# A change to a kernel

A Trainium2 kernel in Tile for eight cores. Each change is traced through the code before it is run; then its result is given, and at the end why.

## The inputs

From the reference program:

~~~python
D_MODEL = 4096
BATCH = 1
SEQ = 256
DEPTH = 2
N_EVEN = (DEPTH + 1) // 2
N_ODD = DEPTH // 2
EPS = 1e-6
ROPE_THETA = 500000.0
HEAD_DIM = 128
ROT_DIM = HEAD_DIM // 4
S5_WIDTH = D_MODEL // 4
S5_GROUP = 16
S5_GROUPS = S5_WIDTH // S5_GROUP
S5_STATE = 64
DIL_PATTERNS = ((128, 1), (512, 4), (2048, 16))
N_DIL = len(DIL_PATTERNS)
DIL_HEADS = D_MODEL // 512
DIL_WIDTH = DIL_HEADS * HEAD_DIM
EVEN_IN = 2 * S5_WIDTH + 3 * N_DIL * DIL_WIDTH + DIL_WIDTH
EVEN_MIX = S5_WIDTH + DIL_WIDTH
MLA_HEADS = D_MODEL // HEAD_DIM
MLA_NOPE = HEAD_DIM - ROT_DIM
MLA_V = HEAD_DIM
Q_RANK = 1536
KV_RANK = 512
IDX_HEADS = D_MODEL // 128
IDX_DIM = 128
IDX_TOPK_MAX = 256
Q_BLOCK = 128
C_WIDTH = MLA_HEADS * MLA_V
ODD_IN = Q_RANK + KV_RANK + ROT_DIM + IDX_DIM + IDX_HEADS + C_WIDTH
kernel_name = 'hybrid_s5_dilated_dsa_trunk'
~~~

The reference program's inputs, by name, type and shape, before any split over the cores:

~~~text
x: bfloat16 [1, 256, 4096]
even_norm: bfloat16 [1, 4096]
even_w_in: bfloat16 [1, 4096, 12288]
s5_lambda_re: bfloat16 [1, 64, 64]
s5_lambda_im: bfloat16 [1, 64, 64]
s5_log_step: bfloat16 [1, 64]
s5_b_re: bfloat16 [1, 64, 64, 16]
s5_b_im: bfloat16 [1, 64, 64, 16]
s5_c_re: bfloat16 [1, 64, 16, 64]
s5_c_im: bfloat16 [1, 64, 16, 64]
s5_d: bfloat16 [1, 1024]
s5_glu_w: bfloat16 [1, 1024, 1024]
s5_glu_b: bfloat16 [1, 1024]
even_w_out: bfloat16 [1, 2048, 4096]
odd_norm: bfloat16 [1, 4096]
odd_w_in: bfloat16 [1, 4096, 6336]
mla_q_norm: bfloat16 [1, 1536]
mla_kv_norm: bfloat16 [1, 512]
idx_k_norm: bfloat16 [1, 128]
mla_w_uq: bfloat16 [1, 1536, 4096]
mla_w_uk: bfloat16 [1, 512, 32, 96]
mla_w_uv: bfloat16 [1, 512, 32, 128]
idx_w_q: bfloat16 [1, 1536, 4096]
odd_w_out: bfloat16 [1, 4096, 4096]
final_norm: bfloat16 [4096]
~~~

## The kernel

This version passes the check below. Parts that the changes do not touch are left out, as marked.

~~~python
import math
import numpy as np
import ml_dtypes
import concourse.bass as bass
from concourse import mybir
F32 = mybir.dt.float32
BF = mybir.dt.bfloat16
F16 = mybir.dt.float16
I32 = mybir.dt.int32
ACT = mybir.ActivationFunctionType
OP = mybir.AluOpType
AX = mybir.AxisListType
GROUPS = [list(range(8))]
EPS = 1e-6
NEG = -1.0e30
# ... lines 16 to 39 left out
def _tables():
# ... lines 41 to 43 left out
    ropeT = np.concatenate([np.concatenate([cos.T, cos.T], 0), np.concatenate([-sin.T, sin.T], 0)], 1)
    ropeT = np.tile(ropeT, (4, 1))
    ropeN = np.concatenate([cos, cos, -sin, sin], 1)
    ropeN = ropeN.reshape(2, 128, 64).transpose(1, 0, 2).reshape(128, 128)
# ... lines 48 to 51 left out
    m0 = np.zeros((128, 3, 384), np.float32)
    for g in range(3):
        a = np.where(ms[g], 0.0, NEG)
        m0[:, g, :128] = a[:128, :128]
        m0[:, g, 128:] = a[128:, :]
    caus = np.where(d >= 0, 0.0, NEG).astype(np.float32)
    causq = np.zeros((8, 32, 256), np.float32)
# ... lines 59 to 65 stand in the diff
        for g in range(8):
            maskB[:, jt, g] = (p // 64 + 2 * jt) == g
    maskC = np.zeros((128, 8), np.float32)
    for c8 in range(8):
        maskC[:, c8] = (p // 16) == c8
    selT = np.zeros((128, 64), np.float32)
# ... lines 72 to 92 stand in the diff
    idf_d = nc.inline_tensor(np.concatenate([np.eye(128, dtype=np.float32), iotas], 1), name="c_idf")
    idb_d = nc.inline_tensor(np.eye(128, dtype=np.float32).astype(bf), name="c_idb")
    pid_a = nc.scalar.partition_id()
    pid_v = nc.vector.partition_id()
    pid_g = nc.gpsimd.partition_id()
    x_d = ins["x"][0]
    win = ins["even_w_in"][0].rearrange("(t p) n -> p t n", p=128)
    wodd_d = ins["odd_w_in"][0].rearrange("(t p) n -> p t n", p=128)
    V, S, G, T = nc.vector, nc.scalar, nc.gpsimd, nc.tensor
    def gather(dst, src, pattern="R p f -> S p R f", sizes=None, stream=None):
        with tc.collective(replica_groups=GROUPS, shared_outs=[dst], sems=1, stream=stream) as cc:
            (r,) = cc.sems
            inc = cc.remote_dma_broadcast_einops(dst, src, remote_sem=r, repeat=pattern, sizes=sizes)
            cc.wait_inc(r, inc, acquire=[dst])
# ... lines 107 to 109 left out
        tc.manual_schedule(engines={mybir.EngineType.PE, mybir.EngineType.SP}),
    ):
        def pmm(name):
            return PS.tile([128, 512], F32, name=name, tag="mm", bufs=2)
        def pt(name, dt=F32):
            return PS.tile([128, 512 if dt == F32 else 1024], dt, name=name, tag="t", bufs=6)
        idb = W.tile([128, 128], BF, name="idb")
        idf = W.tile([128, 384], F32, name="idf")
        ropeT = W.tile([128, 512], F32, name="ropeT")
        wodd = W.tile([128, 32, 280], BF, name="wodd", tag="wodd")
        wuk = W.tile([128, 4, 4, 128], BF, name="wuk")
        wuv = W.tile([128, 4, 512], BF, name="wuv")
        wglu = W.tile([128, 8, 128], BF, name="wglu", tag="wglu")
        xg = W.tile([128, 32, 512], BF, name="xg", tag="big")
        ones = W.tile([128, 128], F32, name="ones")
        V.memset(ones[:], 1.0)
        idh = W.tile([128, 128], F16, name="idh")
        def wblock(name):
            return W.tile([128, 32, 128], BF, name=name, tag="wst", bufs=3)
# ... lines 129 to 144 left out
        def load_q(ta, tb, nm):
            v = ins[nm][0].rearrange("(r i) n -> i r n", i=192)
            nc.sync.dma_start(out=ta, in_=v[:128])
            v2 = ins[nm][0].rearrange("(m z i) n -> z i m n", z=2, i=192)
            for z in range(2):
                nc.sync.dma_start(out=tb[z * 64 : (z + 1) * 64], in_=v2[z, 128:192])
# ... lines 151 to 163 left out
        pid_s = nc.sync.partition_id()
# ... lines 165 to 179 left out
        def after(i, j, cls=mybir.DependencyClass.Sync, reason=mybir.DependencyReason.DATA):
            tc.add_manual_dep(i.ins, j.ins.name, mybir.DependencyInfo(cls, reason), reason="order")
# ... lines 182 to 190 left out
        def rsqrt(dst, src, scale, refine=True):
# ... lines 192 to 196 left out
        def newton(r, v):
            V.tensor_mul(v, v, r)
            V.tensor_mul(v, v, r)
            V.tensor_scalar(v, v, -0.5, 1.5, OP.mult, OP.add)
            V.tensor_mul(r, r, v)
        def bcast_row(col, name, pool):
            dg = pool.tile([128, 2, 128], F32, name=name + "dg", tag="dg")
            for t in range(2):
                V.tensor_scalar(dg[:, t, :], idf[:, :128], col[:, t : t + 1], None, OP.mult)
            r = pt(name)
            T.matmul(r[:, :256], ones[:], dg[:].rearrange("p a b -> p (a b)"), start=True, stop=True)
            return r
        with tc.sbuf_pool(name="A", bufs=1) as A:
# ... lines 210 to 213 left out
            m0 = A.tile([128, 3, 384], BF, name="m0")
# ... lines 215 to 247 left out
            with (
                tc.collective(replica_groups=GROUPS, shared_outs=[*xrec, ssg[:]], sems=4) as cc,
                tc.manual_schedule(engines={mybir.EngineType.Activation, mybir.EngineType.DVE}),
            ):
# ... lines 252 to 264 left out
                for j in range(3):
                    xsent[:] = [V.tensor_copy(xsend[:, j, :], op_[:, j * 256 : (j + 1) * 256])]
                    cc.remote_dma_broadcast_einops(
                        xrec[j], xsend[:, j, :], remote_sem=cc.sems[j], repeat="R p f -> S p R f"
# ... lines 269 to 274 left out
                cc.remote_dma_broadcast_einops(ssg[:], sso[:], remote_sem=cc.sems[3], repeat="R p f -> S p R f")
# ... lines 276 to 303 left out
                for j in range(3):
                    cc.wait_inc(cc.sems[j], 16, acquire=[xrec[j]])
                cc.wait_inc(cc.sems[3], 16, acquire=[ssg[:]])
# ... lines 307 to 318 left out
            wiq = W.tile([128, 12, 512], BF, name="wiq", tag="wiq")
# ... lines 320 to 478 left out
                d = A.tile([128, 256], F32, name=kind + "T", tag=kind + "T", bufs=2)
                sw = A.tile([32, 256], F32, name="sw", tag="sw", bufs=2)
# ... lines 481 to 644 left out
            mixA = W.tile([128, 8, 512], BF, name="mixA", tag="mixA")
# ... lines 646 to 728 left out
            mixB = W.tile([128, 8, 512], BF, name="mixB", tag="mixB")
            gather(mixB[:], b2t[:])
        with tc.sbuf_pool(name="B", bufs=1) as B:
            x1g = B.tile([128, 4, 8, 512], BF, name="x1g", tag="x1g")
            x1T = B.tile([128, 4, 256], F32, name="x1T", tag="x1T")
            x1s = B.tile([128, 4, 512], BF, name="x1s", tag="x1s")
            x1n = B.tile([128, 2, 512], F32, name="x1n")
            bigB = W.tile([128, 16384], BF, name="bigB", tag="big")
            gw23 = bigB[:, :8192].rearrange("p (t n) -> p t n", t=32)
            gate_w += [gw23[:, :, :128], gw23[:, :, 128:]]
            def load_after(mm, dst, src):
                d = nc.sync.dma_start(out=dst, in_=src)
                tc.add_manual_dep(
                    d.ins,
                    mm.ins.name,
                    mybir.DependencyInfo(mybir.DependencyClass.Sync, mybir.DependencyReason.DATA),
                    reason="keep the exchange's bandwidth",
                )
            with tc.collective(replica_groups=GROUPS, shared_outs=[x1g[:]], sems=4) as cc:
                for nt in range(4):
                    ps = xps[nt]
# ... lines 750 to 763 left out
                    cc.remote_dma_broadcast_einops(
                        x1g[:, nt, :, :], x1s[:, nt, :], remote_sem=cc.sems[nt], repeat="R p f -> S p R f"
                    )
                for nt in range(4):
# ... lines 768 to 779 stand in the diff
            nc.scalar.dma_start(out=gki[:], in_=ins["idx_k_norm"].broadcast_to([128, 128]))
# ... lines 781 to 788 stand in the diff
                            x1g[:, nt, r, h * 256 + t * 128 : h * 256 + t * 128 + 128],
                            wodd[:, r * 4 + nt, : 280 - 68 * h],
                            start=(nt == 0 and r == 0 and h == 0),
                            stop=(nt == 3 and r == 7 and h == 1),
                        )
            inproj(0)
            oki_s = B.tile([128, 2, 20], F32, name="oki_s")
            okv_s = B.tile([128, 2, 68], F32, name="okv_s")
            sq = B.tile([128, 512], F32, name="sq")
# ... lines 798 to 806 left out
            xsa = B.tile([128, 8, 2], F32, name="xsa")
            gather(xsa[:], xs[:])
            V.tensor_reduce(xs[:], xsa[:].rearrange("p r t -> p t r"), axis=AX.X, op=OP.add)
            r1 = B.tile([128, 2], F32, name="r1")
# ... lines 811 to 847 stand in the diff
                        gate_w[nb][:, kt, :],
                        x1g[:, kt % 4, kt // 4, :256],
# ... lines 850 to 931 stand in the diff
                T.matmul(sp[:, :128], qi[:, :128], kidxT[:, :128], start=True, stop=True)
                T.matmul(sp[:, 128:384], qi[:, 128:], kidxT[:], start=True, stop=True)
                rl = B.tile([128, 384], F32, name="rl", tag="rl", bufs=2)
                S.activation(rl[:], sp[:, :384], ACT.Relu)
                V.scalar_tensor_tensor(
                    accs[:, 0, :128], rl[:, :128], wi4[:, 0, h : h + 1], accs[:, 0, :128], op0=OP.mult, op1=OP.add
                )
# ... lines 939 to 1036 stand in the diff
                T.matmul(sp[:, :128], qa[:, :128], ka[:, :128], start=True, stop=True)
                T.matmul(sp[:, 128:384], qa[:, 128:], ka[:], start=True, stop=True)
# ... lines 1039 to 1080 stand in the diff
                mx2 = B.tile([128, 2], F32, name="mx2", tag="mx2", bufs=4)
                for t in range(2):
                    sl = slice(0, 128) if t == 0 else slice(128, 384)
                    V.tensor_tensor_reduce(
                        sch[:, sl], sch[:, sl], mka[:, t, : 128 + 128 * t], 1.0, -3.0e38, OP.add, OP.max,
                        mx2[:, t : t + 1],
# ... lines 1087 to 1094 stand in the diff
                    S.activation(
                        sch[:, sl], sch[:, sl], ACT.Exp, bias=sm[h][0][:, t : t + 1], accum_out=ls2[:, t : t + 1]
                    )
                sm[h].append(ls2)
            def sm_b(h):
                sch, ls2 = scall[:, h, :], sm[h][1]
                pb = B.tile([128, 384], F16, name="pb", tag="pb", bufs=2)
                V.reciprocal(ls2[:], ls2[:])
                for t in range(2):
                    sl = slice(0, 128) if t == 0 else slice(128, 384)
                    V.tensor_scalar(pb[:, sl], sch[:, sl], ls2[:, t : t + 1], None, OP.mult)
                sm[h].append(pb)
            def sm_t(h):
                pp = PS.tile([128, 1024], F16, name="ppT", tag="t", bufs=6)
                for i in range(3):
                    T.transpose(pp[:, i * 128 : (i + 1) * 128], sm[h][2][:, i * 128 : (i + 1) * 128], idh[:])
                PTt = B.tile([128, 384], F16, name="PTt", tag="PTt", bufs=2)
                S.activation(PTt[:], pp[:, :384], ACT.Copy)
                sm[h].append(PTt)
            def sm_v(cc, h):
                op, PTt = pt("op"), sm[h][3]
                vh = vv[:, :, h * 128 : (h + 1) * 128]
                T.matmul(op[:, :128], vh[:, 0, :], PTt[:, :128], start=True, stop=True)
                T.matmul(op[:, 128:256], vh[:, 0, :], PTt[:, 128:256], start=True, stop=False)
                T.matmul(op[:, 128:256], vh[:, 1, :], PTt[:, 256:], start=False, stop=True)
                V.tensor_mul(og[:, h, :], op[:, :256], gsall[:, h, :])
# ... lines 1121 to 1163 stand in the diff
            def wout(i):
                t, c0, c1 = ((0, 0, 512), (1, 0, 256), (1, 256, 512))[i]
                for h in range(4):
                    for r in range(8):
                        T.matmul(
# ... lines 1169 to 1187 left out
            def finish(i):
                t, c0, c1 = ((0, 0, 512), (1, 0, 256), (1, 256, 512))[i]
                if i < 2:
                    src = (fsa0, fsa1.rearrange("p r f -> p (r f)"))[i]
# ... lines 1192 to 1199 left out
            with (
                tc.collective(replica_groups=GROUPS, shared_outs=[*oall, fsa[:]], sems=5) as cc,
                tc.manual_schedule(engines={mybir.EngineType.Activation, mybir.EngineType.DVE}),
            ):
                for i in range(3):
                    wout(i)
                    t, c0, c1 = ((0, 0, 512), (1, 0, 256), (1, 256, 512))[i]
                    x2 = x1n[:, t, c0:c1]
                    if i == 2:
                        cc.wait_inc(cc.sems[3], 16, acquire=[fsa0])
                        cc.wait_inc(cc.sems[0], 16, acquire=[oall[0]])
# ... lines 1211 to 1214 left out
                    if i < 2:
                        V.tensor_mul(ofin[:, t, c0:c1], x2, gfin[:, c0:c1])
                        cc.remote_dma_broadcast_einops(
                            oall[i], ofin[:, t, c0:c1], remote_sem=cc.sems[i], repeat="R p f -> S p R f"
                        )
                    S.activation(sq[:, : c1 - c0], x2, ACT.Square, accum_out=fs[:, i : i + 1])
                    if i == 0:
                        cc.remote_dma_broadcast_einops(
                            fsa0, fs[:, :1], remote_sem=cc.sems[3], repeat="R p f -> S p (R f)"
                        )
                    if i == 2:
                        V.tensor_mul(ofin[:, t, c0:c1], x2, gfin[:, c0:c1])
                        cc.remote_dma_broadcast_einops(
                            fsa1, fs[:, 1:3], remote_sem=cc.sems[4], repeat="R p f -> S p R f"
                        )
                        cc.remote_dma_broadcast_einops(
                            oall[i], ofin[:, t, c0:c1], remote_sem=cc.sems[i], repeat="R p f -> S p R f"
                        )
                cc.wait_inc(cc.sems[1], 16, acquire=[oall[1]])
                cc.wait_inc(cc.sems[4], 16, acquire=[fsa1])
                finish(1)
                cc.wait_inc(cc.sems[2], 16, acquire=[oall[2]])
# ... lines 1237 to 1239 left out
~~~

## The check

Each version is built for the chip and then run in the instruction-level simulator with its race detector on. The run must end, and the outputs must be finite and agree with the reference within bounds. A version can fail by a data race, a semaphore race, a deadlock, NaN or inf, wrong values, a read of memory that it has not written, or a refusal by the build. The simulator fills memory that was never written with NaN and refuses most reads of bytes that still belong to an earlier tile. Tile gives a tile its slot at its first write; tiles of one tag take their slots in the order in which the code first writes them, while other ready work may be reordered; a deadlock over slots is found when the kernel is built.

## Change 1, to the kernel above

~~~diff
--- before.py
+++ after.py
@@ -59,7 +59,6 @@
     for c in range(8):
         for t in range(2):
             causq[c, t * 16 : t * 16 + 16] = caus[t * 128 + 16 * c : t * 128 + 16 * c + 16]
-    caus1 = np.concatenate([caus[:128, :128], caus[128:, :]], 1)
     p = np.arange(128)
     maskB = np.zeros((128, 4, 8), np.float32)
     for jt in range(4):
@@ -72,21 +71,22 @@
     for t in range(2):
         for q in range(128):
             selT[q, t * 32 + t * 16 + q % 16] = 1.0
-    rown = np.zeros((8, 32, 1), np.float32)
-    rown[:, 16:] = NEG
-    for c in range(4, 8):
-        rown[c, :16] = NEG
+    rown = np.concatenate([causq, np.full((8, 32, 1), -3.3e38, np.float32)], 2)
+    for c in range(8):
+        for t in range(2):
+            if t == 1 or c >= 4:
+                rown[c, t * 16 : t * 16 + 16, :256] = NEG
+                rown[c, t * 16 : t * 16 + 16, 256] = -2e38
     causq = np.concatenate([causq, rown], 2)
-    return ropeT, ropeN, m0.reshape(128, -1), causq, caus1, maskB.reshape(128, -1), maskC, selT
+    return ropeT, ropeN, m0.reshape(128, -1), causq, maskB.reshape(128, -1), maskC, selT
 def kernel(tc, ins, outs):
     nc = tc.nc
     bf = ml_dtypes.bfloat16
-    ropeT_h, ropeN_h, m0_h, causq_h, caus1_h, maskB_h, maskC_h, selT_h = _tables()
+    ropeT_h, ropeN_h, m0_h, causq_h, maskB_h, maskC_h, selT_h = _tables()
     ropeT_d = nc.inline_tensor(ropeT_h, name="c_ropeT")
     ropeN_d = nc.inline_tensor(ropeN_h, name="c_ropeN")
     m0_d = nc.inline_tensor(m0_h.astype(bf), name="c_m0")
     causq_d = nc.inline_tensor(causq_h.astype(bf), name="c_causq")
-    caus1_d = nc.inline_tensor(caus1_h.astype(bf), name="c_caus1")
     maskBC_d = nc.inline_tensor(np.concatenate([maskB_h, maskC_h], 1).astype(bf), name="c_maskBC")
     selT_d = nc.inline_tensor(selT_h, name="c_selT")
     iotas = np.tile(np.arange(L, dtype=np.float32)[None], (128, 1))
@@ -768,12 +768,15 @@
                     cc.wait_inc(cc.sems[nt], 16, acquire=[x1g[:, nt, :, :]])
             ropeN = B.tile([128, 2, 64], F32, name="ropeN")
             nc.scalar.dma_start(out=ropeN[:].rearrange("p a b -> p (a b)"), in_=ropeN_d[:, :])
-            causq = B.tile([32, 257], BF, name="causq")
+            causq = B.tile([32, 513], BF, name="causq")
             nc.scalar.dma_start(
                 out=causq[:], in_=causq_d[bass.ds(pid_a, 1), :, :].rearrange("o p f -> (o p) f")
             )
-            caus1 = B.tile([128, 384], BF, name="caus1")
-            nc.scalar.dma_start(out=caus1[:], in_=caus1_d[:, :])
+            permh = B.tile([32, 32], F16, name="permh")
+            V.tensor_copy(permh[:, :16], idh[:32, 16:32])
+            V.tensor_copy(permh[:, 16:], idh[:32, :16])
+            rown = B.tile([32, 1], F32, name="rown")
+            V.tensor_copy(rown[:], causq[:, 512:])
             selT = B.tile([128, 64], F32, name="selT")
             nc.scalar.dma_start(out=selT[:], in_=selT_d[:, :])
             gki = B.tile([128, 128], BF, name="gki")
@@ -781,8 +784,8 @@
             gfin = B.tile([128, 512], BF, name="gfin")
             nc.scalar.dma_start(out=gfin[:], in_=ins["final_norm"][:].unsqueeze(0).broadcast_to([128, 512]))
             pin = [pmm("pin0"), pmm("pin1")]
-            def inproj(nt):
-                for t, r in [(t, r) for t in range(2) for r in range(8)]:
+            def inproj(nt, ts=range(2)):
+                for t, r in [(t, r) for t in ts for r in range(8)]:
                     for h in range(2):
                         T.matmul(
                             pin[t][:, : 280 - 68 * h],
@@ -811,37 +814,34 @@
             rsqrt(r1[:], xs[:], 1.0 / 4096)
             inproj(1)
             inproj(2)
-            probe = B.tile([128, 1], BF, name="probe")
-            pr = G.tensor_copy(probe[:], x1g[:, 3, 0, :1])
-            wuqa = W.tile([128, 12, 512], BF, name="wuqa", tag="t16")
-            load_after(pr, gw23, wodd_d[:, :, bass.ds(pid_s * 512 + 2240 + 256, 256)])
-            load_q(wuqa[:, :8, :], wuqa[:, 8:, :], "mla_w_uq")
-            inproj(3)
             cqn = B.tile([128, 2, 192], F32, name="cqn", tag="rl", bufs=2)
             osq = B.tile([128, 2], F32, name="osq")
-            for t in range(2):
-                V.tensor_scalar(cqn[:, t, :], pin[t][:, :192], r1[:, t : t + 1], None, OP.mult)
-                V.tensor_scalar(oki_s[:, t, :], pin[t][:, 192:212], r1[:, t : t + 1], None, OP.mult)
-                V.tensor_scalar(okv_s[:, t, :], pin[t][:, 212:280], r1[:, t : t + 1], None, OP.mult)
-                S.activation(sq[:, :192], cqn[:, t, :], ACT.Square, accum_out=osq[:, t : t + 1])
-            oc = B.tile([128, 2, 704], F32, name="oc", tag="x1T")
-            okv = oc[:].rearrange("p t f -> p (t f)")[:, :1088].rearrange("p (t f) -> p t f", t=2)
-            oki = oc[:].rearrange("p t f -> p (t f)")[:, 1088:].rearrange("p (t f) -> p t f", t=2)
+            oc = B.tile([128, 1408], F32, name="oc", tag="x1T")
+            okv = oc[:, :1088].rearrange("p (t f) -> p t f", t=2)
+            oki = oc[:, 1088:].rearrange("p (t f) -> p t f", t=2)
             osa = B.tile([128, 8, 2], F32, name="osa")
-            with tc.collective(replica_groups=GROUPS, shared_outs=[oc[:], osa[:]], sems=3) as cc:
-                for i, (d, o) in enumerate(((oki, oki_s), (okv, okv_s))):
-                    cc.remote_dma_broadcast_einops(
-                        d.rearrange("p t (r f) -> p t r f", r=8),
-                        o[:],
-                        remote_sem=cc.sems[i],
-                        repeat="R p t f -> S p t R f",
-                    )
-                cc.remote_dma_broadcast_einops(osa[:], osq[:], remote_sem=cc.sems[2], repeat="R p f -> S p R f")
-                cc.wait_inc(cc.sems[0], 16, acquire=[oki])
-                cc.wait_inc(cc.sems[1], 16, acquire=[okv])
-                cc.wait_inc(cc.sems[2], 16, acquire=[osa[:]])
+            cqs = B.tile([128, 4, 256], F16, name="cqs", tag="cqs")
+            cqa = bigB[:, 8192:].bitcast(F16).rearrange("p (z k n) -> p z k n", z=2, k=16)
             gsall = B.tile([128, 4, 256], F32, name="gsall", tag="x1s")
-            def gate(nb, gp, k0, k1, evac=True):
+            mv = W.tile([128, 4096], BF, name="mv", tag="mixA")
+            og = mv[:, :1024].rearrange("p (h f) -> p h f", h=4)
+            vv = mv[:, 1024:2048].bitcast(F16).rearrange("p (t f) -> p t f", t=2)
+            rb1 = mv[:, 2048:2560].bitcast(F32)
+            th2s = mv[:, 2560:3584].bitcast(F32).rearrange("p (t f) -> p t f", t=2)
+            krs = mv[:32, 3584:3840].bitcast(F16)
+            accs = W.tile([128, 2, 256], F32, name="accs", tag="wglu")
+            wuqa = W.tile([128, 12, 512], BF, name="wuqa", tag="t16")
+            wo_v = ins["odd_w_out"][0].rearrange("(r h p) n -> h p r n", r=8, h=4)
+            st = B.tile([128, 6], F32, name="st")
+            rs = B.tile([128, 6], F32, name="rs")
+            rq = B.tile([128, 2], F32, name="rq")
+            rtmp = B.tile([128, 32], F32, name="rtmp")
+            kidxT = B.tile([128, 256], F32, name="kidxT")
+            wi4 = B.tile([128, 2, 4], F32, name="wi4")
+            kq = list(range(8)) + [8, 10, 12, 14]
+            qis, qas, kas, sm = {}, {}, {}, {}
+            man = {mybir.EngineType.Activation, mybir.EngineType.DVE, mybir.EngineType.Pool}
+            def gate(nb, gp, k0, k1):
                 for kt in range(k0, k1):
                     T.matmul(
                         gp[:, :256],
@@ -850,82 +850,40 @@
                         start=(kt == 0),
                         stop=(kt == 31),
                     )
-                if k1 == 32 and evac:
-                    V.tensor_copy(gsall[:, nb, :], gp[:, :256])
-            g0 = pt("gate")
-            gate(0, g0, 0, 8)
-            cqp = pt("cqp")
-            for t in range(2):
-                T.transpose(cqp[:, t * 128 : t * 128 + 128], cqn[:, t, :128], idf[:, :128])
-                T.transpose(cqp[:64, 256 + t * 128 : 384 + t * 128], cqn[:, t, 128:], idf[:, :128])
-            cqs = B.tile([128, 2, 512], F16, name="cqs", tag="cqs")
-            for h, np_ in ((1, 64), (0, 128)):
-                src = cqp[:np_, h * 256 : (h + 1) * 256]
-                S.activation(cqs[:np_, h, :256], src, ACT.Copy, scale=gvf[:np_, h : h + 1])
-                V.scalar_tensor_tensor(
-                    cqs[:np_, h, 256:], src, gvf[:np_, h : h + 1], cqs[:np_, h, :256], op0=OP.mult, op1=OP.subtract
-                )
-            cqa = W.tile([128, 16, 512], F16, name="cqa", tag="wodd")
-            with tc.collective(replica_groups=GROUPS, shared_outs=[cqa[:, :8, :], cqa[:64, 8:, :]], sems=2) as cc:
-                cc.remote_dma_broadcast_einops(
-                    cqa[:64, 8:, :], cqs[:64, 1, :], remote_sem=cc.sems[1], repeat="R p f -> S p R f"
-                )
-                cc.remote_dma_broadcast_einops(
-                    cqa[:, :8, :], cqs[:, 0, :], remote_sem=cc.sems[0], repeat="R p f -> S p R f"
-                )
-                cc.wait_inc(cc.sems[1], 16, acquire=[cqa[:64, 8:, :]])
-                cc.wait_inc(cc.sems[0], 16, acquire=[cqa[:, :8, :]])
-            mv = W.tile([128, 4096], BF, name="mv", tag="mixA")
-            og = mv[:, :1024].rearrange("p (h f) -> p h f", h=4)
-            vv = mv[:, 1024:2048].bitcast(F16).rearrange("p (t f) -> p t f", t=2)
-            rb1 = mv[:, 2048:2560].bitcast(F32)
-            th2s = mv[:, 2560:3584].bitcast(F32).rearrange("p (t f) -> p t f", t=2)
-            rbp1 = bcast_row(r1, "rb1", B)
-            V.tensor_copy(rb1, rbp1[:, :256])
-            gate(0, g0, 8, 32)
-            def silu_gate(nb):
-                g = gsall[:, nb, :]
-                V.tensor_mul(g, g, rb1)
-                th2 = th2s[:, nb % 2, :]
+            def silu_gate(nb, E):
+                g, th2 = gsall[:, nb, :], th2s[:, nb % 2, :]
+                E.tensor_mul(g, g, rb1)
                 S.activation(th2, g, ACT.Tanh, scale=0.5)
-                V.tensor_scalar(th2, th2, 0.5, 0.5, OP.mult, OP.add)
-                V.tensor_mul(g, g, th2)
-            silu_gate(0)
-            g1 = pt("gate")
-            gate(1, g1, 0, 32)
-            silu_gate(1)
-            for m in range(4):
-                if m % 2:
-                    G.tensor_copy(cqa[64:, 8 + 2 * m, :], cqa[:64, 9 + 2 * m, :])
-                else:
-                    S.activation(cqa[64:, 8 + 2 * m, :], cqa[:64, 9 + 2 * m, :], ACT.Copy)
-            kq = list(range(8)) + [8, 10, 12, 14]
-            wo_v = ins["odd_w_out"][0].rearrange("(r h p) n -> h p r n", r=8, h=4)
-            woh = [bigB[:, 8192 + h * 4096 : 12288 + h * 4096].rearrange("p (r n) -> p r n", r=8) for h in range(2)]
-            woh.append(W.tile([128, 8, 512], BF, name="wo2", tag="wst", bufs=3))
-            woh.append(W.tile([128, 8, 512], BF, name="wo3", tag="mixB"))
-            def rope_T(dst, ps, c0=0, E=V):
+                E.tensor_scalar(th2, th2, 0.5, 0.5, OP.mult, OP.add)
+                E.tensor_mul(g, g, th2)
+            def rope_nat(ap, t):
+                V.tensor_mul(rtmp[:, :16], ap[:, 16:32], ropeN[:, t, 32:48])
+                V.tensor_mul(rtmp[:, 16:], ap[:, :16], ropeN[:, t, 48:])
+                V.tensor_mul(ap, ap, ropeN[:, t, :32])
+                V.tensor_add(ap, ap, rtmp[:])
+            def rope_T(dst, ps, c0):
                 sw = B.tile([32, 256], F32, name="sw2", tag="sw2", bufs=2)
                 n = 256 - c0
                 V.stream_shuffle(sw[:, :n], ps[:32, :n], [(i + 16) % 32 for i in range(32)])
                 S.activation(dst[:, c0:], ps[:, :n], ACT.Copy)
-                E.tensor_mul(sw[:, :n], sw[:, :n], ropeT[:32, 256 + c0 :])
-                E.tensor_mul(dst[:32, c0:], dst[:32, c0:], ropeT[:32, c0:256])
-                E.tensor_add(dst[:32, c0:], dst[:32, c0:], sw[:, :n])
-            accs = W.tile([128, 2, 256], F32, name="accs", tag="wglu")
-            V.memset(accs[:], 0.0)
-            qis = {}
+                V.tensor_mul(sw[:, :n], sw[:, :n], ropeT[:32, 256 + c0 :])
+                V.tensor_mul(dst[:32, c0:], dst[:32, c0:], ropeT[:32, c0:256])
+                V.tensor_add(dst[:32, c0:], dst[:32, c0:], sw[:, :n])
             def qidx(h):
+                qi = B.tile([128, 256], F32, name="qi", tag="qi", bufs=3)
+                G.memset(qi[:, :64], 0.0)
                 qp = pmm("qp")
-                for k in range(12):
-                    w = wiq[:, k, h * 128 : (h + 1) * 128]
-                    T.matmul(qp[:, :192], w, cqa[:, kq[k], 64:256], start=(k == 0), stop=False)
-                    mm = T.matmul(qp[:, :192], w, cqa[:, kq[k], 320:], start=False, stop=(k == 11))
-                qi = B.tile([128, 256], F32, name="qi", tag="qi", bufs=3)
-                V.memset(qi[:, :64], 0.0)
+                for z in range(2):
+                    for k in range(12):
+                        T.matmul(
+                            qp[:, :192],
+                            wiq[:, k, h * 128 : (h + 1) * 128],
+                            cqa[:, z, kq[k], 64:],
+                            start=(k == 0 and z == 0),
+                            stop=(k == 11 and z == 1),
+                        )
                 rope_T(qi, qp, 64)
                 qis[h] = qi
-                return mm
             def iscore(h):
                 qi = qis[h]
                 sp = pt("isp")
@@ -939,98 +897,27 @@
                 V.scalar_tensor_tensor(
                     accs[:, 1, :], rl[:, 128:], wi4[:, 1, h : h + 1], accs[:, 1, :], op0=OP.mult, op1=OP.add
                 )
-            mm = qidx(0)
-            for h in range(4):
-                load_after(mm, woh[h][:], wo_v[h]) if h > 1 else load_after(mm, woh[h], wo_v[h])
-            qidx(1)
-            qidx(2)
-            st = B.tile([128, 6], F32, name="st")
-            V.tensor_reduce(st[:, 0:2], osa[:].rearrange("p r t -> p t r"), axis=AX.X, op=OP.add)
-            for t in range(2):
-                S.activation(sq[:, :128], oki[:, t, :128], ACT.Square, accum_out=st[:, 4 + t : 5 + t])
-                S.activation(sq[:], okv[:, t, :512], ACT.Square, accum_out=st[:, 2 + t : 3 + t])
-            V.tensor_scalar(st[:, 0:2], st[:, 0:2], 1.0 / 1536, EPS, OP.mult, OP.add)
-            V.tensor_scalar(st[:, 2:4], st[:, 2:4], 1.0 / 512, EPS, OP.mult, OP.add)
-            V.tensor_scalar(st[:, 4:6], st[:, 4:6], 1.0 / 128, EPS, OP.mult, OP.add)
-            rs = B.tile([128, 6], F32, name="rs")
-            S.activation(rs[:], st[:], ACT.Sqrt)
-            V.reciprocal(rs[:], rs[:])
-            newton(rs[:], st[:])
-            rq = B.tile([128, 2], F32, name="rq")
-            V.tensor_scalar(rq[:], rs[:, :2], 128.0**-0.5, None, OP.mult)
-            rtmp = B.tile([128, 32], F32, name="rtmp")
-            def rope_nat(ap, t):
-                V.tensor_mul(rtmp[:, :16], ap[:, 16:32], ropeN[:, t, 32:48])
-                V.tensor_mul(rtmp[:, 16:], ap[:, :16], ropeN[:, t, 48:])
-                V.tensor_mul(ap, ap, ropeN[:, t, :32])
-                V.tensor_add(ap, ap, rtmp[:])
-            kidxT = B.tile([128, 256], F32, name="kidxT")
-            kp = pt("kp")
-            for t in range(2):
-                ki = oki[:, t, :128]
-                V.scalar_tensor_tensor(ki, ki, rs[:, 4 + t : 5 + t], gki[:], op0=OP.mult, op1=OP.mult)
-                rope_nat(oki[:, t, :32], t)
-                T.transpose(kp[:, t * 128 : (t + 1) * 128], ki, idf[:, :128])
-            V.tensor_copy(kidxT[:], kp[:, :256])
-            wi4 = B.tile([128, 2, 4], F32, name="wi4")
-            for t in range(2):
-                V.tensor_copy(wi4[:, t, :], oki[:, t, bass.ds(pid_v * 4 + 128, 4)])
-            ckvT = B.tile([128, 4, 256], F16, name="ckvT", tag="cqs")
-            for t in range(2):
-                V.tensor_scalar(okv[:, t, :512], okv[:, t, :512], rs[:, 2 + t : 3 + t], None, OP.mult)
-                rope_nat(okv[:, t, 512:544], t)
-            for c2 in range(2):
-                cp = pt("cp")
-                for j in range(2):
-                    for t in range(2):
-                        T.transpose(
-                            cp[:, j * 256 + t * 128 : j * 256 + t * 128 + 128],
-                            okv[:, t, (c2 * 2 + j) * 128 : (c2 * 2 + j + 1) * 128],
-                            idf[:, :128],
-                        )
-                for j in range(2):
-                    c = c2 * 2 + j
-                    S.activation(ckvT[:, c, :], cp[:, j * 256 : (j + 1) * 256], ACT.Copy, scale=gvf[:, 2 + c : 3 + c])
-            krp = pt("krp")
-            for t in range(2):
-                T.transpose(krp[:32, t * 128 : t * 128 + 128], okv[:, t, 512:544], idf[:, :128])
-            krs = mv[:32, 3584:3840].bitcast(F16)
-            V.tensor_copy(krs, krp[:32, :256])
-            rown = B.tile([32, 1], F32, name="rown")
-            V.tensor_copy(rown[:], causq[:, 256:])
-            iscore(0)
-            iscore(1)
-            qidx(3)
-            iscore(2)
-            for t in range(2):
-                vp = pt("vvp")
-                for c in range(4):
-                    T.matmul(vp[:], ckvT[:, c, t * 128 : (t + 1) * 128], wuv[:, c, :], start=(c == 0), stop=(c == 3))
-                V.tensor_copy(vv[:, t, :], vp[:])
-                if t == 0:
-                    iscore(3)
-            scall = W.tile([128, 4, 384], F32, name="scall", tag="wiq")
-            qas, kas = {}, {}
-            sw3 = B.tile([128, 2, 256], F32, name="sw3")
             def uq(h):
                 qp = pmm("uqp")
                 for k in range(12):
                     w = wuqa[:, k, h * 128 : (h + 1) * 128]
-                    T.matmul(qp[:, :256], w, cqa[:, kq[k], :256], start=(k == 0), stop=(k == 11))
-                qa = B.tile([128, 256], F16, name="qa", tag="qa", bufs=2)
-                sl = slice(32 * h, 32 * h + 32)
-                V.stream_shuffle(sw3[sl, 0, :], qp[:32, :256], [(i + 16) % 32 for i in range(32)])
-                V.tensor_mul(sw3[sl, 1, :], qp[:32, :256], ropeT[:32, :256])
-                S.activation(qa[:], qp[:, :256], ACT.Copy)
-                G.tensor_mul(sw3[sl, 0, :], sw3[sl, 0, :], ropeT[sl, 256:])
-                G.tensor_add(qa[:32, :], sw3[sl, 0, :], sw3[sl, 1, :])
-                qas[h] = qa
+                    T.matmul(qp[:, :256], w, cqa[:, 0, kq[k], :], start=(k == 0), stop=(k == 11))
+                qas[h] = B.tile([128, 256], F16, name="qa", tag="qa", bufs=2)
+                S.activation(qas[h][:], qp[:, :256], ACT.Copy)
+            def uk(h):
                 kpp = pt("kpp")
                 for c in range(4):
-                    T.matmul(kpp[:, :256], wuk[:, c, h, :], ckvT[:, c, :], start=(c == 0), stop=(c == 3))
+                    T.matmul(kpp[:, :256], wuk[:, c, h, :], ckvT[:, c, :], start=(c == 0), stop=False)
+                T.matmul(kpp[:, :256], idh[:32, :], krs, start=False, stop=True)
                 kas[h] = B.tile([128, 256], F16, name="ka", tag="ka", bufs=2)
                 S.activation(kas[h][:], kpp[:, :256], ACT.Copy)
-                G.tensor_copy(kas[h][:32, :], krs)
+            def uperm(h):
+                pp = pt("qsw")
+                T.matmul(pp[:32, :256], permh[:], qas[h][:32, :], start=True, stop=True)
+                sw = B.tile([32, 256], F32, name="sw3", tag="sw2", bufs=2)
+                G.tensor_mul(sw[:], pp[:32, :256], ropeT[:32, 256:])
+                G.tensor_mul(qas[h][:32, :], qas[h][:32, :], ropeT[:32, :256])
+                G.tensor_add(qas[h][:32, :], qas[h][:32, :], sw[:])
             def ascore(h):
                 qa, ka = qas[h], kas[h]
                 sp = pt("asp")
@@ -1039,42 +926,218 @@
                 sch = scall[:, h, :]
                 S.activation(sch[:, :128], sp[:, :128], ACT.Copy, scale=rq[:, 0:1])
                 S.activation(sch[:, 128:], sp[:, 128:384], ACT.Copy, scale=rq[:, 1:2])
-                G.tensor_add(sch, sch, caus1[:])
-            uq(0)
+            def vals(t):
+                vp = pt("vvp")
+                for c in range(4):
+                    T.matmul(vp[:], ckvT[:, c, t * 128 : (t + 1) * 128], wuv[:, c, :], start=(c == 0), stop=(c == 3))
+                S.activation(vv[:, t, :], vp[:], ACT.Copy)
+            with (
+                tc.manual_schedule(engines=man),
+                tc.collective(
+                    replica_groups=GROUPS,
+                    shared_outs=[oc[:], osa[:], cqa[:, :, :8, :], cqa[:64, :, 8:, :]],
+                    sems=7,
+                ) as cc,
+            ):
+                def send_o(i, d, o):
+                    cc.remote_dma_broadcast_einops(
+                        d.rearrange("p t (r f) -> p t r f", r=8),
+                        o[:],
+                        remote_sem=cc.sems[i],
+                        repeat="R p t f -> S p t R f",
+                    )
+                inproj(3, [0])
+                V.tensor_scalar(cqn[:, 0, :], pin[0][:, :192], r1[:, 0:1], None, OP.mult)
+                V.tensor_scalar(oki_s[:, 0, :], pin[0][:, 192:212], r1[:, 0:1], None, OP.mult)
+                V.tensor_scalar(okv_s[:, 0, :], pin[0][:, 212:280], r1[:, 0:1], None, OP.mult)
+                S.activation(sq[:, :192], cqn[:, 0, :], ACT.Square, accum_out=osq[:, 0:1])
+                inproj(3, [1])
+                V.tensor_scalar(cqn[:, 1, :], pin[1][:, :192], r1[:, 1:2], None, OP.mult)
+                V.tensor_scalar(oki_s[:, 1, :], pin[1][:, 192:212], r1[:, 1:2], None, OP.mult)
+                V.tensor_scalar(okv_s[:, 1, :], pin[1][:, 212:280], r1[:, 1:2], None, OP.mult)
+                S.activation(sq[:, :192], cqn[:, 1, :], ACT.Square, accum_out=osq[:, 1:2])
+                G.memset(accs[:], 0.0)
+                send_o(0, oki, oki_s)
+                cc.remote_dma_broadcast_einops(osa[:], osq[:], remote_sem=cc.sems[1], repeat="R p f -> S p R f")
+                g0 = pt("gate")
+                cqp = [pt("cqp0"), pt("cqp1")]
+                T.transpose(cqp[0][:, :128], cqn[:, 0, :128], idf[:, :128])
+                T.transpose(cqp[1][:64, :128], cqn[:, 0, 128:], idf[:, :128])
+                gate(0, g0, 0, 3)
+                T.transpose(cqp[0][:, 128:256], cqn[:, 1, :128], idf[:, :128])
+                T.transpose(cqp[1][:64, 128:256], cqn[:, 1, 128:], idf[:, :128])
+                for h in range(2):
+                    np_ = 128 - 64 * h
+                    S.activation(cqs[:np_, h, :], cqp[h][:np_, :256], ACT.Copy, scale=gvf[:np_, h : h + 1])
+                for h in range(2):
+                    np_ = 128 - 64 * h
+                    lo = V.scalar_tensor_tensor(
+                        cqs[:np_, 2 + h, :],
+                        cqp[h][:np_, :256],
+                        gvf[:np_, h : h + 1],
+                        cqs[:np_, h, :],
+                        op0=OP.mult,
+                        op1=OP.subtract,
+                    )
+                for i, (z, h) in enumerate(((0, 0), (0, 1), (1, 0), (1, 1))):
+                    cc.remote_dma_broadcast_einops(
+                        cqa[:, z, :8, :] if h == 0 else cqa[:64, z, 8:, :],
+                        cqs[: 128 - 64 * h, 2 * z + h, :],
+                        remote_sem=cc.sems[2 + i],
+                        repeat="R p f -> S p R f",
+                    )
+                send_o(6, okv, okv_s)
+                load_after(lo, gw23, wodd_d[:, :, bass.ds(pid_s * 512 + 2240 + 256, 256)])
+                load_q(wuqa[:, :8, :], wuqa[:, 8:, :], "mla_w_uq")
+                woh = []
+                wo01 = W.tile([128, 2, 8, 512], BF, name="wo01", tag="wodd")
+                for h in range(4):
+                    if h < 2:
+                        woh.append(wo01[:, h, :, :])
+                    else:
+                        woh.append(W.tile([128, 8, 512], BF, name=f"wo{h}", tag=("wst", "mixB")[h - 2], bufs=(3, 1)[h - 2])[:])
+                    nc.sync.dma_start(out=woh[h], in_=wo_v[h])
+                dgr = B.tile([128, 2, 128], F32, name="dgr", tag="dg")
+                V.tensor_scalar(dgr[:, 0, :], idf[:, :128], r1[:, 0:1], None, OP.mult)
+                V.tensor_scalar(dgr[:, 1, :], idf[:, :128], r1[:, 1:2], None, OP.mult)
+                gate(0, g0, 3, 16)
+                rbp1 = pt("rb1")
+                T.matmul(rbp1[:, :256], ones[:], dgr[:].rearrange("p a b -> p (a b)"), start=True, stop=True)
+                S.activation(rb1, rbp1[:, :256], ACT.Copy)
+                gate(0, g0, 16, 32)
+                cc.wait_inc(cc.sems[0], 16, acquire=[oki])
+                cc.wait_inc(cc.sems[1], 16, acquire=[osa[:]])
+                for t in range(2):
+                    S.activation(sq[:, :128], oki[:, t, :128], ACT.Square, accum_out=st[:, 2 + t : 3 + t])
+                V.tensor_reduce(st[:, 0:2], osa[:].rearrange("p r t -> p t r"), axis=AX.X, op=OP.add)
+                V.tensor_scalar(st[:, 0:2], st[:, 0:2], 1.0 / 1536, EPS, OP.mult, OP.add)
+                V.tensor_scalar(st[:, 2:4], st[:, 2:4], 1.0 / 128, EPS, OP.mult, OP.add)
+                S.activation(rs[:, :4], st[:, :4], ACT.Sqrt)
+                V.reciprocal(rs[:, :4], rs[:, :4])
+                newton(rs[:, :4], st[:, :4])
+                V.tensor_scalar(rq[:], rs[:, :2], 128.0**-0.5, None, OP.mult)
+                for t in range(2):
+                    ki = oki[:, t, :128]
+                    V.scalar_tensor_tensor(ki, ki, rs[:, 2 + t : 3 + t], gki[:], op0=OP.mult, op1=OP.mult)
+                    rope_nat(oki[:, t, :32], t)
+                S.activation(gsall[:, 0, :], g0[:, :256], ACT.Copy)
+                g1 = pt("gate")
+                gate(1, g1, 0, 20)
+                kp = pt("kp")
+                for t in range(2):
+                    T.transpose(kp[:, t * 128 : (t + 1) * 128], oki[:, t, :128], idf[:, :128])
+                gate(1, g1, 20, 32)
+                S.activation(kidxT[:], kp[:, :256], ACT.Copy)
+                for t in range(2):
+                    V.tensor_copy(wi4[:, t, :], oki[:, t, bass.ds(pid_v * 4 + 128, 4)])
+                cc.wait_inc(cc.sems[2], 16, acquire=[cqa[:, 0, :8, :]])
+                for z in range(2):
+                    if z:
+                        cc.wait_inc(cc.sems[4], 16, acquire=[cqa[:, 1, :8, :]])
+                    cc.wait_inc(cc.sems[3 + 2 * z], 16, acquire=[cqa[:64, z, 8:, :]])
+                    pair = cqa[:, z, 8:, :].rearrange("p (m o) n -> p m o n", o=2)
+                    V.tensor_copy(pair[64:, :, 0, :], pair[:64, :, 1, :])
+                S.activation(gsall[:, 1, :], g1[:, :256], ACT.Copy)
+                cc.wait_inc(cc.sems[6], 16, acquire=[okv])
+                qidx(0)
+                for t in range(2):
+                    S.activation(sq[:], okv[:, t, :512], ACT.Square, accum_out=st[:, 4 + t : 5 + t])
+                V.tensor_scalar(st[:, 4:6], st[:, 4:6], 1.0 / 512, EPS, OP.mult, OP.add)
+                S.activation(rs[:, 4:], st[:, 4:], ACT.Sqrt)
+                V.reciprocal(rs[:, 4:], rs[:, 4:])
+                newton(rs[:, 4:], st[:, 4:])
+                for t in range(2):
+                    rope_nat(okv[:, t, 512:544], t)
+                    S.activation(okv[:, t, :512], okv[:, t, :512], ACT.Copy, scale=rs[:, 4 + t : 5 + t])
+                qidx(1)
+                for nb in range(2):
+                    silu_gate(nb, G)
+                iscore(0)
+                ckvT = B.tile([128, 4, 256], F16, name="ckvT", tag="cqs")
+                for c2 in range(2):
+                    cp = pt("cp")
+                    for j in range(2):
+                        for t in range(2):
+                            T.transpose(
+                                cp[:, j * 256 + t * 128 : j * 256 + t * 128 + 128],
+                                okv[:, t, (c2 * 2 + j) * 128 : (c2 * 2 + j + 1) * 128],
+                                idf[:, :128],
+                            )
+                    for j in range(2):
+                        c = c2 * 2 + j
+                        S.activation(
+                            ckvT[:, c, :], cp[:, j * 256 : (j + 1) * 256], ACT.Copy, scale=gvf[:, 2 + c : 3 + c]
+                        )
+                krp = pt("krp")
+                for t in range(2):
+                    T.transpose(krp[:32, t * 128 : t * 128 + 128], okv[:, t, 512:544], idf[:, :128])
+                qidx(2)
+                S.activation(krs, krp[:32, :256], ACT.Copy)
+                iscore(1)
+                qidx(3)
+                iscore(2)
+                vals(0)
+                iscore(3)
             accr = W.tile([128, 512], F32, name="accr", tag="xoT")
-            with tc.collective(replica_groups=GROUPS, shared_outs=[accr[:]], sems=1) as cc:
+            scall = W.tile([128, 4, 384], F32, name="scall", tag="wiq")
+            wk = B.tile([32, 256], F32, name="wk", tag="dg")
+            m8 = B.tile([32, 8], F32, name="m8")
+            mk = B.tile([32, 256], BF, name="mk")
+            mka = B.tile([128, 2, 256], BF, name="mka")
+            with (
+                tc.manual_schedule(engines=man),
+                tc.collective(replica_groups=GROUPS, shared_outs=[accr[:], mka[:]], sems=2) as cc,
+            ):
                 inc = cc.remote_dma_broadcast_einops(
                     accr[:],
                     accs[:].rearrange("p a b -> p (a b)"),
                     remote_sem=cc.sems[0],
                     rearrange="R (S a) f -> S (R a) f",
                 )
+                vals(1)
+                uk(0)
+                uq(0)
+                uperm(0)
                 cc.wait_inc(cc.sems[0], inc, acquire=[accr[:]])
-            tkp = pt("tkp")
-            for t in range(2):
-                T.matmul(
-                    tkp[:32, :256], selT[:, t * 32 : t * 32 + 32], accr[:, t * 256 : (t + 1) * 256],
-                    start=(t == 0), stop=(t == 1),
-                )
-            wk = B.tile([32, 256], F32, name="wk", tag="dg")
-            m8 = B.tile([32, 8], F32, name="m8")
-            mk = B.tile([32, 256], BF, name="mk")
-            with tc.high_priority():
+                tkp = pt("tkp")
+                for t in range(2):
+                    T.matmul(
+                        tkp[:32, :256],
+                        selT[:, t * 32 : t * 32 + 32],
+                        accr[:, t * 256 : (t + 1) * 256],
+                        start=(t == 0),
+                        stop=(t == 1),
+                    )
                 V.tensor_add(wk[:], tkp[:32, :256], causq[:, :256])
                 for _ in range(8):
                     V.max(out=m8[:], in_=wk[:])
                     V.match_replace(out=wk[:], in_to_replace=m8[:], in_values=wk[:], imm_value=-3.0e38)
-                V.tensor_scalar(mk[:], wk[:], -2.0e38, rown[:, 0:1], OP.is_gt, OP.mult)
-            mka = B.tile([128, 2, 256], BF, name="mka")
-            gather(mka[:], mk[:], "R (t a) k -> S (R a) t k", sizes=dict(t=2))
-            uq(1)
-            ascore(0)
-            uq(2)
-            ascore(1)
-            uq(3)
-            ascore(2)
+                V.scalar_tensor_tensor(
+                    mk[:], wk[:], rown[:, 0:1], causq[:, 256:512], op0=OP.is_gt, op1=OP.mult
+                )
+                uk(1)
+                uq(1)
+                ascore(0)
+                uperm(1)
+                uk(2)
+                uq(2)
+                ascore(1)
+                uperm(2)
+                uk(3)
+                uq(3)
+                ascore(2)
+                uperm(3)
+                cc.remote_dma_broadcast_einops(
+                    mka[:], mk[:], remote_sem=cc.sems[1], repeat="R (t a) k -> S (R a) t k", sizes=dict(t=2)
+                )
+                g2, g3 = pt("gate"), pt("gate")
+                gate(2, g2, 0, 10)
+                ascore(3)
+                gate(2, g2, 10, 32)
+                S.activation(gsall[:, 2, :], g2[:, :256], ACT.Copy)
+                silu_gate(2, G)
+                cc.wait_inc(cc.sems[1], 16, acquire=[mka[:]])
             oga = W.tile([128, 4, 8, 256], BF, name="oga", tag="t16")
-            sm = {}
             rf = B.tile([128, 2], F32, name="rf")
             def sm_a(h):
                 sch = scall[:, h, :]
@@ -1087,8 +1150,6 @@
                     )
                 V.tensor_scalar(mx2[:], mx2[:], -1.0, None, OP.mult)
                 sm[h] = [mx2]
-            def sm_e(h):
-                sch = scall[:, h, :]
                 ls2 = B.tile([128, 2], F32, name="ls2", tag="ls2", bufs=4)
                 for t in range(2):
                     sl = slice(0, 128) if t == 0 else slice(128, 384)
@@ -1121,43 +1182,34 @@
                 cc.remote_dma_broadcast_einops(
                     oga[:, h, :, :], og[:, h, :], remote_sem=cc.sems[h], repeat="R p f -> S p R f"
                 )
-            with tc.collective(replica_groups=GROUPS, shared_outs=[oga[:]], sems=4) as cc:
-                with tc.manual_schedule(engines={mybir.EngineType.Activation, mybir.EngineType.DVE}):
-                    ascore(3)
-                    g2 = pt("gate")
-                    gate(2, g2, 0, 32, False)
-                    g3 = pt("gate")
-                    gate(3, g3, 0, 12)
-                    sm_a(0)
-                    sm_e(0)
-                    sm_a(1)
-                    sm_e(1)
-                    sm_b(0)
-                    sm_t(0)
-                    V.tensor_mul(gsall[:, 2, :], g2[:, :256], rb1)
-                    sm_a(2)
-                    S.activation(th2s[:, 0, :], gsall[:, 2, :], ACT.Tanh, scale=0.5)
-                    sm_b(1)
-                    gate(3, g3, 12, 16)
-                    sm_v(cc, 0)
-                    sm_t(1)
-                    sm_e(2)
-                    sm_a(3)
-                    V.tensor_scalar(th2s[:, 0, :], th2s[:, 0, :], 0.5, 0.5, OP.mult, OP.add)
-                    V.tensor_mul(gsall[:, 2, :], gsall[:, 2, :], th2s[:, 0, :])
-                    gate(3, g3, 16, 20)
-                    sm_v(cc, 1)
-                    sm_b(2)
-                    sm_t(2)
-                    sm_e(3)
-                    gate(3, g3, 20, 26)
-                    sm_v(cc, 2)
-                    sm_b(3)
-                    sm_t(3)
-                    gate(3, g3, 26, 32)
-                    silu_gate(3)
-                    sm_v(cc, 3)
-                    S.activation(rf[:, :1], ones[:, :1], ACT.Sqrt)
+            with (
+                tc.manual_schedule(engines=man),
+                tc.collective(replica_groups=GROUPS, shared_outs=[oga[:]], sems=4) as cc,
+            ):
+                sm_a(0)
+                sm_a(1)
+                sm_b(0)
+                sm_t(0)
+                sm_a(2)
+                gate(3, g3, 0, 6)
+                sm_v(cc, 0)
+                sm_b(1)
+                gate(3, g3, 6, 12)
+                sm_t(1)
+                sm_a(3)
+                gate(3, g3, 12, 22)
+                sm_v(cc, 1)
+                sm_b(2)
+                gate(3, g3, 22, 28)
+                sm_t(2)
+                gate(3, g3, 28, 32)
+                S.activation(gsall[:, 3, :], g3[:, :256], ACT.Copy)
+                sm_v(cc, 2)
+                sm_b(3)
+                sm_t(3)
+                silu_gate(3, V)
+                sm_v(cc, 3)
+                S.activation(rf[:, :1], ones[:, :1], ACT.Sqrt)
                 for h in range(4):
                     cc.wait_inc(cc.sems[h], 16, acquire=[oga[:, h, :, :]])
             x2p = [pmm("x2p0"), pmm("x2p1"), pt("x2p2")]
~~~

### Trace

1. The hunks in the diff's order.
   - `_tables`: `caus1` goes. `rown` becomes [8,32,257], so `causq` is [8,32,513].
   - Constants: the `caus1` tile goes; `causq` becomes [32,513] BF; `permh` [32,32] F16 is added; `rown` moves up.
   - `inproj` gains a `ts` argument.
   - Projection: the probe, the old gathers of `oc`/`osa`/`cqa`, and the old `uq` with `sw3` go. `cqa` moves to `bigB[:, 8192:]`; `wo01` takes tag `wodd`; new helpers `uk`, `uperm` and `vals` appear.
   - One collective with seven semaphores covers `oc`, `osa` and `cqa`; one with two covers `accr` and `mka`. Pool joins the manually scheduled engines.
   - Softmax: `sm_e` is folded into `sm_a`, and the schedule is reordered.

2. Table shapes. `causq` has 256 columns and `rown` 257, so the concatenation has 513, matching the tile [32,513]. The threshold is column 512 and the multiplier is columns 256 to 511. The old read `causq[:, 256:]` is gone, and `causq_d` is indexed with one core id as before. The widths agree.

3. Does the mask keep its meaning without `caus1`? Take core 0, t=0 (queries 0 to 15): threshold -3.3e38, multiplier the causal row. After eight rounds the replaced entries hold -3.0e38, which exceeds the threshold, so every comparison yields 1 and the row is causal. Take core 4, t=0 (queries 64 to 79): threshold -2e38, multiplier NEG. Selected entries (-3.0e38) give 0; all others, the future ones at about -1e30 included, give NEG. Such a row has at least 65 causal keys and 64 are taken, so a future key is not selected. The magnitude 3.3e38 is still finite in BF. The values are right.

4. `cqa` bytes. `bigB` has 16384 BF elements; the upper 8192 two-byte elements are 2·16·256 = 8192 F16. The lower half is `gw23`. The old `woh[0]` and `woh[1]` in that upper half move to `wo01`: 2·8·512 = 8192 elements, against 32·280 = 8960 for `wodd`, so the slot fits. The last reads of `wodd` are `inproj(3, [0])` and `inproj(3, [1])`, written before `wo01`'s first write.

5. Which bytes of `cqa` are read? `kq` is 0 to 7, then 8, 10, 12, 14. The lower halves of blocks 8 to 15 arrive under sems 3 and 5. The upper halves of the even ones come from `V.tensor_copy(pair[64:, :, 0, :], pair[:64, :, 1, :])`, shape [64,4,256] on both sides. The copy follows `cc.wait_inc(cc.sems[3 + 2 * z], ...)`: 3 for z=0, 5 for z=1. Blocks 0 to 7 wait on 2 and 4. Sends use `2 + i`: i=0 is (0,0) on sem 2, i=1 is (0,1) on 3, i=2 is (1,0) on 4, i=3 is (1,1) on 5; `okv` is on 6. Each semaphore has one increment source and one wait, so the question of a shared count closes here.

6. `permh`: column m<16 holds a one at row 16+m, and columns 16 to 31 a one at row m-16. With K=32, the product `permh.T @ qa[:32]` swaps the two halves, which is the permutation of the old `stream_shuffle`. Both operands are F16 on partitions 0 to 31, and the output is [32,256] fp32 in one bank.

7. Who consumes that product? The lines are:
   `pp = pt("qsw")`
   `T.matmul(pp[:32, :256], permh[:], qas[h][:32, :], start=True, stop=True)`
   `G.tensor_mul(sw[:], pp[:32, :256], ropeT[:32, 256:])`.
   `pt` returns `PS.tile(... tag="t", bufs=6)`, the pool whose tiles every matmul writes, and TensorE writes only to PSUM. So `pp` is a PSUM tile. `G` is `nc.gpsimd`, fixed by `V, S, G, T = nc.vector, nc.scalar, nc.gpsimd, nc.tensor`. The multiply therefore has a PSUM input on GpSimd.

8. Is there a route by which that is legal? The Trainium skill's PSUM page states that GpSimd has no read or write port to PSUM, and that the back end's verifier rejects any GpSimd op with a PSUM operand. The engine is named outright rather than left to the scheduler, so no other engine can be substituted. The removed `uq` kept to the rule: `V.stream_shuffle` and `V.tensor_mul` read `qp`, and `G` read only `sw3` and `ropeT`. In the new helper nothing copies `pp` to SBUF first. `uperm(0)` through `uperm(3)` are all called unconditionally, so the operand is in every build. The suspicion stands.

9. The other Pool uses. `silu_gate(nb, G)` reads `gsall`, `rb1` and `th2s`, views of SBUF tiles; `G.memset(qi[:, :64], 0.0)` and `G.memset(accs[:], 0.0)` write SBUF. The last two lines of `uperm` use `qas[h]`, `ropeT` and `sw`, all SBUF. `g0` to `g3` reach `gsall` through `S.activation`. Only the one line in `uperm` breaks the rule.

10. `uk` adds `krs` through `T.matmul(kpp[:, :256], idh[:32, :], krs, start=False, stop=True)` where the removed code overwrote rows 0 to 31. That is equal only if `wuk` gives zero in those rows. The loading of `wuk` is among the lines left out, so this stays undecided.

11. Softmax lists: `sm_a` sets index 0 and appends `ls2` as 1, `sm_b` appends 2, `sm_t` 3, and `sm_v` reads 3. Each head runs a, b, t, v in that order. `mka` is awaited under sem 1 before the first `sm_a`. `g3` is taken before `ascore(3)` and filled over 0–6, 6–12, 12–22, 22–28, 28–32, which covers all 32 steps.

12. Weighing: tables, indices, semaphores and lists hold where printed. The PSUM operand on GpSimd is certain, independent of schedule, and is met while the kernel is being built, ahead of anything the simulator could observe. The `wuk` question would show only at run time. The forecast is that the build refuses the kernel at `G.tensor_mul(sw[:], pp[:32, :256], ...)`.

Verdict before the run: the build refuses it (chance of passing: 3 in 100).

### Result

The version was refused by the build.

~~~text
ValueError: I-2352 (InstTensorTensor): ins[0], tensor 'qsw_2349', is in PSUM, which the Pool engine (nc.gpsimd) cannot read or write, and the compiler refuses it. Issue this instruction on nc.vector or nc.scalar, or give it a tensor in SBUF
~~~

## Trying a fix

Step 7 of the trace found this fault. Tensor 'qsw_2349' is the tile of `pp = pt("qsw")`, and ins[0] is `pp[:32, :256]` in `uperm`. The permutation may stay on TensorE; its product needs a reader with a PSUM port, and `V` has one, without an extra copy.

~~~diff
--- before.py
+++ after.py
@@ -916,5 +916,5 @@
                 T.matmul(pp[:32, :256], permh[:], qas[h][:32, :], start=True, stop=True)
                 sw = B.tile([32, 256], F32, name="sw3", tag="sw2", bufs=2)
-                G.tensor_mul(sw[:], pp[:32, :256], ropeT[:32, 256:])
+                V.tensor_mul(sw[:], pp[:32, :256], ropeT[:32, 256:])
                 G.tensor_mul(qas[h][:32, :], qas[h][:32, :], ropeT[:32, :256])
                 G.tensor_add(qas[h][:32, :], qas[h][:32, :], sw[:])
~~~

VectorE may read one PSUM input beside the SBUF view of `ropeT`, and the two remaining `G` lines see only SBUF. Slot counts do not change. On the manually ordered DVE, `uperm(1)` to `uperm(3)` now queue behind the top-k rounds, but their operands come from earlier work, so no cycle arises. The unprinted contents of `wuk` in rows 0 to 31, and any other fault that the refusal hid, remain the risk; a pass is likely. Chance of passing: 85 in 100.

The patched version passed the check.

The run confirms the patch as a cure: the Pool no longer touches `pp`, and the patched version, not run on a chip, passed. It takes one multiply per `uperm` call, four in all, off the Pool: in `uperm(1)` to `uperm(3)` that line now follows the eight `V.max` rounds in DVE order. A copy of `pp` into `sw` by an engine with PSUM access would keep the multiply on `G`. No other order was tried.

## Why change 1 failed

The deciding rule is that GpSimd can neither read nor write PSUM, as the Trainium skill's PSUM page states. The engine is written explicitly, so no automatic choice could move the instruction elsewhere.

In the removed `uq`, `V.stream_shuffle` and `V.tensor_mul` read the PSUM tile `qp` and wrote `sw3` in SBUF, and the Pool then worked on `sw3`. That intermediate SBUF tile is what the change lost.

On a chip. The build refuses this version, so no program exists and nothing reaches a chip.

The trace in hindsight. The forecast was right; steps 7 and 8 decided it.

Step 8 has one false statement: "`G` read only `sw3` and `ropeT`". The removed `uq` also held `G.tensor_copy(kas[h][:32, :], krs)`, so the Pool read `krs` too; `krs` is a view of `mv`, an SBUF tile, so the conclusion holds.

Step 11's "`g3` is taken before `ascore(3)`" holds only for the call of `pt`. Tile gives `g3` its slot at its first write, in `gate(3, g3, 0, 6)`, which comes after `ascore(3)` and `sm_t(0)`.

Step 10 left the zero rows of `wuk` open because its loading is left out. The patched version keeps that `uk` line and passed the check's comparison, which answers the doubt for the simulator. The faulty version was refused before it could run, so the change's tables, semaphores and softmax order were not exercised in it, but were in the patched version.

To carry over. When a change moves elementwise work onto `nc.gpsimd` or replaces a shuffle by a matmul, trace each Pool operand, inputs and output alike, back to its allocation; none may lie in PSUM. A tile from a PSUM pool must be read by VectorE or ScalarE, which either does the work itself or first copies the tile to SBUF for the Pool.
